# MoE unit stream re-ordered: small-job output units split around the large job's up units, with drain, transpose, gather and selection positions and one overlaid tile moved to match

A Trainium2 kernel in raw Bass, reviewed for correctness before it was run.

## The reference

~~~python
import jax, jax.numpy as jnp
from jax import lax
import numpy as np
D_MODEL = 1024
BATCH = 1
SEQ = 256
DEPTH = 2
N_A_LAYERS = DEPTH // 2
RET_HEADS = D_MODEL // 256
RET_DK = 256
RET_DV = 512
RET_CHUNK = 128
ATT_HEADS = D_MODEL // 128
ATT_HD = 128
MOBA_BLOCK = 256
MOBA_TOPK = 3
MOBA_QCHUNK = 16
D_FF = 2816
N_EXPERTS = 8
MOE_TOP_K = 2
D_FF_EXPERT = 3584
ALPHA = (2 * DEPTH) ** 0.25
BETA = (8 * DEPTH) ** -0.25
LN_EPS = 1e-5
GN_EPS = 1e-6
NEG_INF = -1e30
kernel_name = 'hybrid_retnet_moba_yoco_moe'
def layer_norm(x, g, b):
    xf = x.astype(jnp.float32)
    mu = jnp.mean(xf, -1, keepdims=True)
    var = jnp.mean(jnp.square(xf - mu), -1, keepdims=True)
    return ((xf - mu) * lax.rsqrt(var + LN_EPS) * g + b).astype(x.dtype)
def swiglu(x, w_in, w_out):
    gate, up = jnp.split(x @ w_in, 2, axis=-1)
    return (jax.nn.silu(gate) * up) @ w_out
def moe_swiglu(x, router, w_in, w_out):
    B, T, D = x.shape
    xt = x.reshape(B * T, D)
    logits = (xt @ router).astype(jnp.float32)
    top_v, top_i = lax.top_k(logits, MOE_TOP_K)
    top_w = jax.nn.softmax(top_v, axis=-1)
    gates = jnp.sum(jax.nn.one_hot(top_i, N_EXPERTS, dtype=jnp.float32) * top_w[..., None], axis=1)
    out = jnp.zeros_like(xt)
    for e in range(N_EXPERTS):
        out = out + gates[:, e:e + 1].astype(x.dtype) * swiglu(xt, w_in[e], w_out[e])
    return out.reshape(B, T, D)
def retention(x, w_in, gn_g, gn_b, w_out):
    B, T, _ = x.shape
    H, DK, DV, C = RET_HEADS, RET_DK, RET_DV, RET_CHUNK
    n = T // C
    q, k, v, g = jnp.split(x @ w_in, [H * DK, 2 * H * DK, 2 * H * DK + H * DV], axis=-1)
    def to_chunks(t, d):
        return t.astype(jnp.float32).reshape(B, n, C, H, d).transpose(1, 0, 3, 2, 4)
    qc = to_chunks(q, DK)
    kc = to_chunks(k * DK ** -0.5, DK)
    vc = to_chunks(v, DV)
    lg = jnp.log1p(-jnp.exp2(-5.0 - jnp.arange(H, dtype=jnp.float32)))
    i = jnp.arange(C)
    rel = i[:, None] - i[None, :]
    inner_decay = jnp.where(rel >= 0, jnp.exp(jnp.maximum(rel, 0) * lg[:, None, None]), 0.0)
    q_decay = jnp.exp((i + 1) * lg[:, None])[..., None]
    k_decay = jnp.exp((C - 1 - i) * lg[:, None])[..., None]
    chunk_decay = jnp.exp(C * lg)[:, None, None]
    def step(state, inp):
        qi, ki, vi = inp
        att = jnp.einsum('bhid,bhjd->bhij', qi, ki) * inner_decay
        y = (jnp.einsum('bhij,bhjv->bhiv', att, vi)
             + jnp.einsum('bhid,bhdv->bhiv', qi * q_decay, state))
        state = state * chunk_decay + jnp.einsum('bhjd,bhjv->bhdv', ki * k_decay, vi)
        return state, y
    s0 = jnp.zeros((B, H, DK, DV), jnp.float32)
    _, ys = lax.scan(step, s0, (qc, kc, vc))
    y = ys.transpose(1, 0, 3, 2, 4).reshape(B, T, H, DV)
    mu = jnp.mean(y, -1, keepdims=True)
    var = jnp.mean(jnp.square(y - mu), -1, keepdims=True)
    yn = ((y - mu) * lax.rsqrt(var + GN_EPS)).reshape(B, T, H * DV) * gn_g + gn_b
    return (jax.nn.silu(g) * yn.astype(x.dtype)) @ w_out
def shared_kv(h, kv_w):
    B, T, _ = h.shape
    k, v = jnp.split(h @ kv_w, 2, axis=-1)
    nb = -(-T // MOBA_BLOCK)
    pad = nb * MOBA_BLOCK - T
    def to_heads(t):
        t = t.reshape(B, T, ATT_HEADS, ATT_HD).transpose(0, 2, 1, 3)
        return jnp.pad(t, ((0, 0), (0, 0), (0, pad), (0, 0)))
    kp, vp = to_heads(k), to_heads(v)
    k_mean = kp.reshape(B, ATT_HEADS, nb, MOBA_BLOCK, ATT_HD).mean(axis=3)
    return kp, vp, k_mean
def moba_attention(x, w_q, w_out, kp, vp, k_mean):
    B, T, _ = x.shape
    H, HD, BL = ATT_HEADS, ATT_HD, MOBA_BLOCK
    nb = k_mean.shape[2]
    ks = min(MOBA_TOPK, nb)
    scale = HD ** -0.5
    slopes = jnp.exp2(-8.0 / H * (jnp.arange(H, dtype=jnp.float32) + 1.0))
    q = (x @ w_q).reshape(B, T, H, HD).transpose(0, 2, 1, 3)
    gate = jnp.einsum('bhtd,bhnd->bhtn', q, k_mean).astype(jnp.float32)
    qblk = jnp.arange(T) // BL
    past = jnp.arange(nb)[None, :] < qblk[:, None]
    _, sel = lax.top_k(jnp.where(past, gate, NEG_INF), ks)
    kb = kp.reshape(B, H, nb, BL, HD)
    vb = vp.reshape(B, H, nb, BL, HD)
    gather = jax.vmap(jax.vmap(lambda blocks, ix: blocks[ix]))
    offs = jnp.arange(BL)
    def attend(c):
        t0 = c * MOBA_QCHUNK
        blk = t0 // BL
        tq = t0 + jnp.arange(MOBA_QCHUNK)
        qc = lax.dynamic_slice_in_dim(q, t0, MOBA_QCHUNK, axis=2)
        ic = lax.dynamic_slice_in_dim(sel, t0, MOBA_QCHUNK, axis=2)
        kg, vg = gather(kb, ic), gather(vb, ic)
        sg = jnp.einsum('bhqd,bhqnkd->bhqnk', qc, kg).astype(jnp.float32) * scale
        kpos = ic[..., None] * BL + offs
        dist_g = (tq[None, None, :, None, None] - kpos).astype(jnp.float32)
        sg = sg - slopes[None, :, None, None, None] * dist_g
        sg = jnp.where((ic < blk)[..., None], sg, NEG_INF)
        ko = lax.dynamic_slice_in_dim(kp, blk * BL, BL, axis=2)
        vo = lax.dynamic_slice_in_dim(vp, blk * BL, BL, axis=2)
        so = jnp.einsum('bhqd,bhkd->bhqk', qc, ko).astype(jnp.float32) * scale
        opos = blk * BL + offs
        dist_o = (tq[:, None] - opos[None, :]).astype(jnp.float32)
        so = so - slopes[None, :, None, None] * dist_o[None, None]
        so = jnp.where((opos[None, :] <= tq[:, None])[None, None], so, NEG_INF)
        s_all = jnp.concatenate([sg.reshape(B, H, MOBA_QCHUNK, ks * BL), so], axis=-1)
        p = jax.nn.softmax(s_all, axis=-1).astype(vp.dtype)
        pg = p[..., :ks * BL].reshape(B, H, MOBA_QCHUNK, ks, BL)
        po = p[..., ks * BL:]
        return (jnp.einsum('bhqnk,bhqnkd->bhqd', pg, vg)
                + jnp.einsum('bhqk,bhkd->bhqd', po, vo))
    outs = lax.map(attend, jnp.arange(T // MOBA_QCHUNK))
    o = outs.transpose(1, 0, 3, 2, 4).reshape(B, T, H * HD)
    return o @ w_out
def setup_inputs(seed: int = 0) -> dict:
    key = jax.random.key(seed)
    ks = jax.random.split(key, 16)
    D = D_MODEL
    n_a = N_A_LAYERS
    n_b = DEPTH - n_a
    n_dense = (DEPTH + 1) // 2
    n_moe = DEPTH // 2
    qk_w = RET_HEADS * RET_DK
    v_w = RET_HEADS * RET_DV
    def nrm(k, shape, scale):
        return jax.random.normal(k, shape, jnp.float32) * scale
    x = nrm(ks[0], (BATCH, SEQ, D), 1.0)
    ln_g = 1.0 + nrm(ks[1], (DEPTH, 2, D), 0.02)
    ln_b = nrm(ks[2], (DEPTH, 2, D), 0.02)
    col_scale = jnp.concatenate([jnp.ones((2 * qk_w,), jnp.float32),
                                 jnp.full((v_w,), BETA, jnp.float32),
                                 jnp.ones((v_w,), jnp.float32)])
    ret_w_in = nrm(ks[3], (n_a, D, 2 * qk_w + 2 * v_w), D ** -0.5) * col_scale
    ret_gn_g = 1.0 + nrm(ks[4], (n_a, v_w), 0.02)
    ret_gn_b = nrm(ks[5], (n_a, v_w), 0.02)
    ret_w_out = nrm(ks[6], (n_a, v_w, D), BETA * v_w ** -0.5)
    kv_scale = jnp.concatenate([jnp.ones((D,), jnp.float32), jnp.full((D,), BETA, jnp.float32)])
    kv_w = nrm(ks[7], (D, 2 * ATT_HEADS * ATT_HD), D ** -0.5) * kv_scale
    moba_w_q = nrm(ks[8], (n_b, D, ATT_HEADS * ATT_HD), D ** -0.5)
    moba_w_out = nrm(ks[9], (n_b, ATT_HEADS * ATT_HD, D), BETA * D ** -0.5)
    ffn_w_in = nrm(ks[10], (n_dense, D, 2 * D_FF), D ** -0.5)
    ffn_w_out = nrm(ks[11], (n_dense, D_FF, D), BETA * D_FF ** -0.5)
    moe_router = nrm(ks[12], (n_moe, D, N_EXPERTS), D ** -0.5)
    moe_w_in = nrm(ks[13], (n_moe, N_EXPERTS, D, 2 * D_FF_EXPERT), D ** -0.5)
    moe_w_out = nrm(ks[14], (n_moe, N_EXPERTS, D_FF_EXPERT, D), BETA * D_FF_EXPERT ** -0.5)
    return {'x': x, 'ln_g': ln_g, 'ln_b': ln_b,
            'ret_w_in': ret_w_in, 'ret_gn_g': ret_gn_g, 'ret_gn_b': ret_gn_b, 'ret_w_out': ret_w_out,
            'kv_w': kv_w, 'moba_w_q': moba_w_q, 'moba_w_out': moba_w_out,
            'ffn_w_in': ffn_w_in, 'ffn_w_out': ffn_w_out,
            'moe_router': moe_router, 'moe_w_in': moe_w_in, 'moe_w_out': moe_w_out}
def reference(x, ln_g, ln_b, ret_w_in, ret_gn_g, ret_gn_b, ret_w_out, kv_w, moba_w_q, moba_w_out,
              ffn_w_in, ffn_w_out, moe_router, moe_w_in, moe_w_out):
    h = x
    kp = vp = k_mean = None
    for layer in range(DEPTH):
        if layer < N_A_LAYERS:
            mix = retention(h, ret_w_in[layer], ret_gn_g[layer], ret_gn_b[layer], ret_w_out[layer])
        else:
            j = layer - N_A_LAYERS
            mix = moba_attention(h, moba_w_q[j], moba_w_out[j], kp, vp, k_mean)
        h = layer_norm(ALPHA * h + mix, ln_g[layer, 0], ln_b[layer, 0])
        if layer % 2 == 0:
            f = swiglu(h, ffn_w_in[layer // 2], ffn_w_out[layer // 2])
        else:
            f = moe_swiglu(h, moe_router[layer // 2], moe_w_in[layer // 2], moe_w_out[layer // 2])
        h = layer_norm(ALPHA * h + f, ln_g[layer, 1], ln_b[layer, 1])
        if layer == N_A_LAYERS - 1:
            kp, vp, k_mean = shared_kv(h, kv_w)
    return h
_drawn_inputs = setup_inputs
def setup_inputs(seed=0):
    import zlib
    import numpy as np
    out = dict(_drawn_inputs(seed))
    spreads = {}
    factors = {'ret_gn_g': 7.605, 'ret_gn_b': 8.0}
    for name, (base, spread) in spreads.items():
        noise = np.random.default_rng([zlib.crc32(name.encode()), seed]).standard_normal(out[name].shape)
        drawn = base * np.exp(spread * noise) if base else spread * noise
        out[name] = __import__('jax').numpy.asarray(drawn.astype(out[name].dtype))
    for name, factor in factors.items():
        out[name] = (out[name] * factor).astype(out[name].dtype)
    return out
~~~

## The kernel before

This version passed the check below.

Parts that the change does not touch are left out, as marked.

~~~python
import math
from contextlib import ExitStack
import concourse.bass as bass
import concourse.mybir as mybir
ALU = mybir.AluOpType
ACT = mybir.ActivationFunctionType
AX = mybir.AxisListType
F32 = mybir.dt.float32
F32R = mybir.dt.float32r
U32 = mybir.dt.uint32
I32 = mybir.dt.int32
P = 128
BANK = 512
RAW = 6
SPLIT = 3
AHEAD = 3
UNIT = 2048
PIECES = 4
WARM = (10, 12)
ROUTER_WARM = (12, 3, 6, 3)
ALIGN = 512
LN_EPS, GN_EPS = 1e-5, 1e-6
NEVER = 3e38
def build(nc, x, ln_g, ln_b, ret_w_in, ret_gn_g, ret_gn_b, ret_w_out, kv_w, moba_w_q, moba_w_out,
          ffn_w_in, ffn_w_out, moe_router, moe_w_in, moe_w_out, out):
    _, SEQ, D = x.shape
    T = SEQ // P
    KD = D // P
    DEPTH = ln_g.shape[0]
    ALPHA = (2 * DEPTH) ** 0.25
    RH = D // 256
    VW = ret_w_out.shape[1]
    DV = VW // RH
    RIN = ret_w_in.shape[2]
    AH = D // P
    FF = ffn_w_out.shape[1]
    FB = 256
    NFB = FF // FB
    EX = moe_router.shape[2]
    EFF = moe_w_out.shape[2]
    NEB = EFF // BANK
    assert T == 2 and KD == 8 and DV == BANK and NFB % 2 == 1 and EX == 8
    U_RET_IN = 0
    U_RET_OUT = U_RET_IN + RIN // BANK * 2
    U_FFN = U_RET_OUT + VW // P // 2
    U_KVQ = U_FFN + 3 * NFB
    U_ATT_OUT = U_KVQ + 3 * D // BANK * 2
    U_MOE = U_ATT_OUT + KD // 2
    MRAW = 8
    MSPLIT = 4
    JOB_UNITS = 42
    JOBS = EX
    W = 2 * BANK
    BLOCK_UNITS = [4, 4, 4, 2]
    BIG_STREAM = [(part, b, q) for part, b in (("gate", 0), ("up", 0), ("gate", 1), ("out", 0), ("up", 1), ("gate", 2),
                                               ("out", 1), ("up", 2), ("gate", 3), ("up", 3), ("out", 2), ("out", 3))
                  for q in range(BLOCK_UNITS[b])]
    assert EFF == 3 * W + BANK and len(BIG_STREAM) == JOB_UNITS and U_MOE % SPLIT == 0 and JOB_UNITS % RAW == 0
    HALF = P // 2
    POSITION = [0, 4, 1, 5, 2, 6, 3, 7]
    FIRST_SMALL = 4
    SMALL = [position >= FIRST_SMALL for position in POSITION]
    BIGS, SMALLS = SMALL.count(False), SMALL.count(True)
    FIRST_KEY = 1 << 14
    assert not SMALL[0] and SMALL[-1]
    BIG_SILU = {3: (0, 0), 4: (0, 1), 11: (1, 0), 12: (1, 1), 23: (2, 0), 24: (2, 1), 33: (3, 0)}
    BIG_MUL = {7: (0, 0), 8: (0, 1), 19: (1, 0), 20: (1, 1), 31: (2, 0), 32: (2, 1), 35: (3, 0)}
    BIG_TURN = {8: (0, 0), 10: (0, 1), 20: (1, 0), 22: (1, 1), 32: (2, 0), 34: (2, 1), 37: (3, 0)}
    BIG_LO = {9: (0, 0), 11: (0, 1), 21: (1, 0), 23: (1, 1), 33: (2, 0), 35: (2, 1), 38: (3, 0)}
    def units_of(j, part, b):
        return [(j, part, b, q) for q in range(BLOCK_UNITS[b])]
    LAST = len(BLOCK_UNITS) - 1
    STREAM, START = [], {}
    for pair in range(JOBS // 2):
        for b in range(LAST + 1):
            big, small = 2 * pair, 2 * pair + 1
            end = pair == JOBS // 2 - 1 and b == LAST
            START[big, b] = len(STREAM)
            small_out = units_of(small, "out", b - 1) if b else units_of(small - 2, "out", LAST) if pair else []
            STREAM += units_of(big, "gate", b) + small_out[:2 if end else None] + units_of(big, "up", b)
            START[small, b] = len(STREAM)
            if b < LAST:
                STREAM += units_of(small, "gate", b) + units_of(big, "out", b) + units_of(small, "up", b)
            else:
                STREAM += units_of(small, "gate", b) + units_of(small, "up", b) + units_of(big, "out", b)
            if end:
                STREAM += small_out[2:] + units_of(small, "out", b)
    END = {(j, part, b): n for n, (j, part, b, q) in enumerate(STREAM)}
    assert len(STREAM) == len(set(STREAM)) == JOBS * JOB_UNITS
    BIG_BLOCKS = [(j, b) for j in range(0, JOBS, 2) for b in range(LAST + 1)]
    SMALL_BLOCKS = [(j + 1, b) for j, b in BIG_BLOCKS]
    BIG_HALVES = [(j, b, half) for j, b in BIG_BLOCKS for half in range(BLOCK_UNITS[b] // 2)]
    SILU_AT = {END[j, "gate", b] + half: (j, b, half) for j, b, half in BIG_HALVES}
    MUL_AT = {END[j, "up", b] + half: (j, b, half) for j, b, half in BIG_HALVES}
    TURN_AT = {END[j, "up", b] + 1 + 2 * half: (j, b, half) for j, b, half in BIG_HALVES}
    LO_AT = {END[j, "up", b] + 2 + 2 * half: (j, b, half) for j, b, half in BIG_HALVES}
    GATE_AT = {END[j, "gate", b]: (j, b) for j, b in SMALL_BLOCKS}
    GATE_TURN_AT = {END[j, "gate", b] + 2: (j, b) for j, b in SMALL_BLOCKS}
    UP_AT = {END[j, "up", b]: (j, b) for j, b in SMALL_BLOCKS}
    UP_TURN_AT = {END[j, "up", b] + 1: (j, b) for j, b in SMALL_BLOCKS}
    SMALL_MUL_AT = {END[j, "up", b] + 2: (j, b) for j, b in SMALL_BLOCKS}
    SMALL_HI_AT = {END[j, "up", b] + 2: (j, b) for j, b in SMALL_BLOCKS}
    SMALL_LO_AT = {END[j, "up", b] + 3: (j, b) for j, b in SMALL_BLOCKS}
    GATHER_AT = {START[j, b] + i: (pair, k) for pair in range(1, JOBS // 2)
                 for k, (j, b, i) in enumerate([(2 * pair - 2, 1, 5), (2 * pair - 2, 1, 7), (2 * pair - 2, 1, 9),
                                                (2 * pair - 1, 1, 5), (2 * pair - 1, 1, 7), (2 * pair - 1, 1, 9),
                                                (2 * pair - 2, 2, 5), (2 * pair - 2, 2, 7)])}
    SEL_AT = {START[j - j % 2, 2] + 1 + 3 * (j % 2): j for j in range(JOBS)}
    Y_AT = {END[j, "out", LAST] + j % 2: j for j in range(JOBS - 1)}
    SCATTER_AT = {END[j, "out", LAST] + (4 + 4 * t if SMALL[j] else 3 + 3 * t): (j, t) for j in range(JOBS - 2) for t in range(T)}
    SCATTER_AT.update({END[JOBS - 2, "out", LAST] + 3 + t: (JOBS - 2, t) for t in range(T)})
    ADD_AT = {n + 1: jt for n, jt in SCATTER_AT.items()}
    FIRST_GATHER = 5
    assert len(GATHER_AT) == KD * (JOBS // 2 - 1) and max(ADD_AT) == len(STREAM) and max(SMALL_LO_AT) < len(STREAM)
    QK_DRAINED = 4 + RH
    DR_XT = [0, QK_DRAINED + RH, QK_DRAINED + RH + 4, QK_DRAINED + RH + 14]
    FILLED_XT = [0, 4, 8, 12]
    ret_in = ret_w_in.rearrange("a (k p) n -> p (a k) n", p=P)
    ret_out = ret_w_out.rearrange("a (k p) n -> p (a k) n", p=P)
    kv_in = kv_w.rearrange("(k p) n -> p k n", p=P)
    q_in = moba_w_q.rearrange("a (k p) n -> p (a k) n", p=P)
    att_out = moba_w_out.rearrange("a (k p) n -> p (a k) n", p=P)
    ffn_in = ffn_w_in.rearrange("a (k p) n -> p (a k) n", p=P)
    ffn_out = ffn_w_out.rearrange("a (k p) n -> p (a k) n", p=P)
    moe_in = moe_w_in.rearrange("a e (k p) n -> p (a e k) n", p=P)
    moe_out = moe_w_out.rearrange("a e (k p) n -> p (a e k) n", p=P)
    router_in = moe_router.rearrange("a (k p) n -> p (a k) n", p=P)
    x_rows = x.rearrange("b (t p) d -> p (b t) d", p=P)
    out_rows = out.rearrange("b (t p) d -> p (b t) d", p=P)
    KVQ_DRAINED = DR_XT[2] + 4
    LAST_SUM = [U_FFN - 1, U_KVQ - 1, U_MOE - 1]
    IN_SLOTS = 24
    QK_UNITS = 8
    ctx = ExitStack()
    with ctx:
        def sem(name):
            return ctx.enter_context(nc.semaphore(name))
        map_at = [(nc.sbuf_base + 31) // 32 * 32]
        def place(name, shape, dt=F32, at=None):
            size = (math.prod(shape[1:]) * 4 + 31) // 32 * 32
            line = ALIGN if size >= ALIGN else 32
            start = (map_at[0] + line - 1) // line * line if at is None else at
            assert start + size <= nc.sbuf_usable_end, name
            if at is None:
                map_at[0] = start + size
            return nc.alloc_sbuf_tensor_at(name, shape, dt, offset=start), start
        raw, _ = place("raw", [P, RAW, UNIT])
        whi, _ = place("whi", [P, SPLIT, UNIT], F32R)
        wlo, _ = place("wlo", [P, SPLIT, UNIT], F32R)
        h, _ = place("h", [P, T, D])
        xT_hi, xT_at = place("xT_hi", [P, KD, SEQ], F32R)
        xT_lo, _ = place("xT_lo", [P, KD, SEQ], F32R)
        xT, _ = place("xT", [P, KD, SEQ], at=xT_at)
        ident, _ = place("ident", [P, P])
        eps, _ = place("eps", [P, 2])
        row_sum, _ = place("row_sum", [P, T])
        neg_mean, _ = place("neg_mean", [P, T])
        square_sum, _ = place("square_sum", [P, T])
        std, _ = place("std", [P, T])
        spare, _ = place("spare", [P, 1])
        rstd, _ = place("rstd", [P, T])
        router, _ = place("router", [P, KD, EX])
        iota_expert, _ = place("iota_expert", [P, EX])
        area = map_at[0]
        qkT, _ = place("qkT", [P, 2 * KD, SEQ])
        zT_hi, zT_at = place("zT_hi", [P, VW // P, SEQ], F32R)
        vals, vals_at = place("vals", [P, RH, T, DV])
        zT_lo, _ = place("zT_lo", [P, VW // P, SEQ], F32R, at=vals_at)
        gated, _ = place("gated", [P, RH, T, DV])
        decay, _ = place("decay", [P, RH, SEQ])
        attT, _ = place("attT", [P, 2, 3 * P])
        gn, _ = place("gn", [P, 2, 2, DV])
        normed, _ = place("normed", [P, T, DV])
        gstats, _ = place("gstats", [P, T, 6])
        gmv, _ = place("gmv", [P, T, 2])
        gstd, _ = place("gstd", [P, T])
        grstd, _ = place("grstd", [P, T])
        map_at[0] = area
        ln_gb, ln_gb_at = place("ln_gb", [P, 2, D])
        ones, _ = place("ones", [P, P])
        before, _ = place("before", [P, P])
        iota_slot, _ = place("iota_slot", [P, P])
        iota_twice, _ = place("iota_twice", [P, 2, HALF])
        merge, _ = place("merge", [P, HALF])
        key_low, _ = place("key_low", [P, EX])
        capacity, _ = place("capacity", [P, EX])
        key_limit, _ = place("key_limit", [P, EX])
        past, past_at = place("past", [P, T, SEQ])
        assert map_at[0] <= zT_at
        shared = map_at[0]
        centred, _ = place("centred", [P, T, D], at=shared)
        act2, _ = place("act2", [P, 2 * FB])
        hid2, _ = place("hid2", [P, 2 * FB])
        fT_hi, _ = place("fT_hi", [P, 2, 2, SEQ], F32R)
        fT_lo, _ = place("fT_lo", [P, 2, 2, SEQ], F32R)
        att_v, _ = place("att_v", [P, D // BANK, T, BANK])
        kqT, _ = place("kqT", [P, 2 * KD, SEQ])
        prob, _ = place("prob", [P, T, AH, SEQ])
        pT, _ = place("pT", [P, 2, 3 * P])
        neg_max, _ = place("neg_max", [P, T, AH])
        psum_p, _ = place("psum_p", [P, T, AH])
        inv_p, _ = place("inv_p", [P, T, AH])
        map_at[0] = shared
        h_hi, _ = place("h_hi", [P, T, D], F32R)
        h_lo, _ = place("h_lo", [P, T, D], F32R)
        xg_big = [place(f"xg_big{i}", [P, KD, 2, P], F32R, at=xT_at + i * 8192)[0] for i in range(2)]
        y_hi = [place(f"y_hi{i}", [P, D], F32R, at=xT_at + i * 8192)[0] for i in range(2)]
        y_lo = [place(f"y_lo{i}", [P, D], F32R, at=xT_at + i * 8192 + 4096)[0] for i in range(2)]
        ln_last, _ = place("ln_last", [P, 2, D], at=xT_at)
        whi_more, _ = place("whi_more", [P, UNIT], F32R, at=ln_gb_at)
        xg_again, _ = place("xg_again", [P, KD, 2, P], F32R, at=ln_gb_at)
        wlo_more, _ = place("wlo_more", [P, UNIT], F32R)
        xg_small = [place(f"xg_small{i}", [P, KD, P], F32R)[0] for i in range(2)]
        act4, act4_at = place("act4", [P, W])
        rows4, _ = place("rows4", [P, W], at=act4_at)
        act_small, _ = place("act_small", [P, BANK], at=past_at)
        gT_hi, gT_at = place("gT_hi", [P, 8, P], F32R)
        gT_last, _ = place("gT_last", [P, 8, P], F32R, at=gT_at)
        gT_lo, gT_lo_at = place("gT_lo", [P, 8, P], F32R)
        gT_small, gT_small_at = place("gT_small", [P, 8, P], F32R)
        y_hi_last, _ = place("y_hi_last", [P, D], F32R, at=gT_lo_at)
        y_lo_last, _ = place("y_lo_last", [P, D], F32R, at=gT_small_at)
        sel, _ = place("sel", [P, 2, T, 2 * P], F32R)
        selT = [place(f"selT{i}", [P, T * P], F32R)[0] for i in range(2)]
        logits, _ = place("logits", [P, T, EX])
        top, _ = place("top", [P, T, 8])
        top_i, _ = place("top_i", [P, T, 8], U32)
        top_f, _ = place("top_f", [P, 2, T])
        hot, _ = place("hot", [P, 2, T, EX])
        hot_w, _ = place("hot_w", [P, 2, T, EX])
        member, _ = place("member", [P, T, EX])
        two, _ = place("two", [P, 4, T])
        slot_expert, _ = place("slot_expert", [P, T, EX])
        gate_expert, _ = place("gate_expert", [P, T, EX])
        slot_of, _ = place("slot_of", [P, T, 2 * EX])
        gate_of, _ = place("gate_of", [P, T, 1 + EX])
        key, _ = place("key", [P, EX])
        key_sorted, _ = place("key_sorted", [P, EX])
        expert_at, _ = place("expert_at", [P, EX], U32)
        expert_f, _ = place("expert_f", [P, EX])
        is_at, _ = place("is_at", [P, EX, EX])
        by_position, _ = place("by_position", [P, T, EX, EX])
        excess, _ = place("excess", [P, EX])
        most, _ = place("most", [P, 1])
        over, _ = place("over", [P, 1], I32)
        more_raw, _ = place("more_raw", [P, MRAW - RAW, UNIT])
        ps = ctx.enter_context(nc.psum_tensor("ps", [P, 8, BANK], F32))
        landed = [sem(f"landed{i}") for i in range(MRAW)]
        first_piece = [sem(f"first_piece{i}") for i in range(PIECES - 1)]
        first_hi = sem("first_hi")
        first_lo = sem("first_lo")
        hi_done = sem("hi_done")
        lo_done = sem("lo_done")
        unit_used = sem("unit_used")
        x_landed = sem("x_landed")
        gn_landed = [sem(f"gn_landed{i}") for i in range(RH)]
        ln_landed = [sem(f"ln_landed{i}") for i in range(4)]
        router_landed = sem("router_landed")
        stored = sem("stored")
        zeroed = sem("zeroed")
        tables = sem("tables")
        rel_ready = sem("rel_ready")
        decay_exp = sem("decay_exp")
        decay_ready = sem("decay_ready")
        filled = sem("filled")
        act_drained = sem("act_drained")
        dve_drained = sem("dve_drained")
        score_done = sem("score_done")
        att_ready = sem("att_ready")
        silu_g = sem("silu_g")
        ret_y = sem("ret_y")
        gn_var = sem("gn_var")
        gn_std = sem("gn_std")
# ... lines 274 to 372 left out
        MOE_UNITS = JOBS * JOB_UNITS
        U_AGAIN = U_MOE + MOE_UNITS
# ... lines 375 to 380 left out
        def landings(slot, n):
            dense = len([u for u in range(U_MOE) if u % RAW == slot])
            return dense + len([i for i in range(n) if moe_slot(i) == slot])
        def moe_split(n):
            s = n % MSPLIT
# ... lines 386 to 390 left out
        def moe_source(part, b, q, e):
            if part == "out":
                return moe_out[:, bass.ds(e * (EFF // P) + 8 * b + 2 * q, 2), :], 2
            col = (part == "up") * EFF + b * W
            if b < 3:
                return moe_in[:, bass.ds(e * KD + 2 * q, 2), bass.ds(col, W)], 2
# ... lines 397 to 411 left out
        def gT_small_of(j, b):
            return gT_last if (j, b) == (JOBS - 1, LAST) else gT_small
        GATHERS = gathers(JOBS // 2)
        BIG_COPIES = KD * (JOBS // 2 - 1)
        block = ctx.enter_context(nc.Block())
        @block.sync
        def _(sp):
# ... lines 419 to 453 left out
            for pair in range(AH // 2):
                for i, w in enumerate((kv_in, q_in)):
                    load_unit(sp, U_KVQ + 2 + 2 * pair + i, 0, w[:, 0:KD, pair * FB:(pair + 1) * FB], KD)
            value_units(10, 1)
# ... lines 458 to 465 left out
            experts = {0: 0}
            for n, (j, part, b, q) in enumerate(STREAM):
                if n == RAW:
                    sp.wait_ge(h_ready, T * 2 + 1)
# ... lines 470 to 491 left out
        def _(pool):
            def load_gn(head):
                cols = slice(head * DV, (head + 1) * DV)
                for n, w in enumerate((ret_gn_g, ret_gn_b)):
                    pool.dma_start(gn[:, head % 2, n, :], w[0:1, cols].partition_broadcast(P)
                                   ).then_inc(gn_landed[head], 16)
            def load_ln(n):
                for k, w in enumerate((ln_g, ln_b)):
                    pool.dma_start((ln_last if n == 3 else ln_gb)[:, k, :], w[n // 2:n // 2 + 1, n % 2, :].partition_broadcast(P)
                                   ).then_inc(ln_landed[n], 16)
# ... lines 502 to 553 left out
            for n in (1, 2):
                pool.wait_ge(h_ready, T * n)
                load_ln(n)
            def select(q, t, small, position):
                if small:
                    dst, table = sel[:, q % 2, t, P:2 * P], iota_twice[:, :, :].rearrange("p a n -> p (a n)")
                else:
                    dst, table = sel[:, q % 2, t, 0:P], iota_slot[:, :]
                pool.tensor_scalar(dst, table, slot_of[:, t, position:position + 1], None,
                                   ALU.is_equal).then_inc(sel_ready, 1)
            pool.wait_ge(slots_ready, 1)
            for pair in range(1, JOBS // 2):
                if pair >= 2:
                    pool.wait_ge(selT_done, 2 * pair - 2)
                for t in range(T):
                    for j in (2 * pair, 2 * pair + 1):
                        select(pair, t, SMALL[j], POSITION[j])
            pool.wait_ge(unit_used, U_MOE + END[JOBS - 2, "up", 1] + 1)
            load_ln(3)
        @block.scalar
        def _(act):
# ... lines 575 to 666 left out
            def drain_fT(b, buf=0):
                if b is None:
                    act.wait_ge(fT_done, 1)
                    nc.scalar.activation(fT_hi[:, buf], bank(2, 2), ACT.Copy).then_inc(fT_hi_done, 1)
# ... lines 671 to 674 left out
            def ffn_pair(r, first=False, last=False):
                for half in range(2):
                    u, b = U_FFN + 2 + 3 * half, 2 * r + half + 1
                    split_hi(act, u + AHEAD, r)
                    drain_fT(None if first and half == 0 else b - 1)
                    unit_done(act, u, r)
                    nc.scalar.activation(act2[:, :], ps[:, 6 * (1 - half), :], ACT.Silu).then_inc(f_silu, 1)
# ... lines 682 to 778 left out
            def big_drains(n):
                if n in SILU_AT:
                    j, b, half = SILU_AT[n]
                    moe_unit_done(END[j, "gate", b])
                    if blocks(j, b) > 1:
                        act.wait_ge(up_turned, blocks(j, b) - 1)
                    silu_gate(half)
                if n in TURN_AT:
                    j, b, half = TURN_AT[n]
                    act.wait_ge(big_turned, 7 * (j // 2) + 2 * b + half + 1)
                    hidden_hi(half, turn_bank(j, b, half))
            def small_drains(n):
                if n in GATE_TURN_AT:
                    j, b = GATE_TURN_AT[n]
                    w = BLOCK_UNITS[b] * P
                    act.wait_ge(gate_turned, blocks(j, b))
                    if blocks(j, b) > 1:
                        act.wait_ge(small_lo, blocks(j, b) - 1)
                    nc.scalar.activation(act_small[:, 0:w], ps[:, 0, 0:w], ACT.Silu).then_inc(small_silu, 1)
                if n in SMALL_HI_AT:
                    j, b = SMALL_HI_AT[n]
                    c = 2 * BLOCK_UNITS[b]
                    moe_unit_done(n)
# ... lines 802 to 827 left out
            for n in range(MOE_UNITS):
# ... lines 829 to 831 left out
                small_drains(n)
                if n in SEL_AT:
                    copy_selT(SEL_AT[n], 3)
                if n in (1, 5):
                    if n == 1:
# ... lines 837 to 877 left out
        def _(dve):
# ... lines 879 to 894 left out
            def drain_columns(u, dst, at, scale):
                unit_done(dve, u, 0)
                nc.vector.tensor_scalar(dst, bank(at, 2), scale, None, ALU.mult).then_inc(dve_drained, 1)
            def norm_mean(n, t):
                if n < 3:
# ... lines 900 to 903 left out
                    then(nc.vector.scalar_tensor_tensor(out=h[:, t, :], in0=h[:, t, :], scalar=ALPHA,
                                                        in1=ps[:, 2 + 2 * t:4 + 2 * t, :].rearrange("p b n -> p (b n)"),
                                                        op0=ALU.mult, op1=ALU.add, accum_out=row_sum[:, t:t + 1]))
                nc.vector.tensor_scalar(neg_mean[:, t:t + 1], row_sum[:, t:t + 1], -1.0 / D, None,
                                        ALU.mult).then_inc(ln_mean, 1)
                dve.wait_ge(ln_mean, T * n + t + 1)
# ... lines 910 to 1006 left out
            def drain_fT(b, buf=0):
                if b is None:
                    dve.wait_ge(fT_hi_done, 1)
                    lo_of(fT_lo[:, buf], bank(2, 2), fT_hi[:, buf]).then_inc(fT_lo_done, 1)
# ... lines 1011 to 1014 left out
            def ffn_pair(r, first=False, last=False):
                for half in range(2):
                    u, b = U_FFN + 2 + 3 * half, 2 * r + half + 1
                    split_lo(dve, u + AHEAD, r)
                    drain_fT(None if first and half == 0 else b - 1)
                    unit_done(dve, u + 1, r)
                    dve.wait_ge(f_silu, b + 1)
# ... lines 1022 to 1057 left out
            def probabilities(pair):
                dve.wait_ge(p_exp, 2 * T * (pair + 1))
                then(nc.vector.reciprocal(inv_p[:, :, 2 * pair:2 * pair + 2], psum_p[:, :, 2 * pair:2 * pair + 2]))
                for t in range(T):
                    for head in (2 * pair, 2 * pair + 1):
                        p = prob[:, t, head, 0:P * (t + 1)]
                        ins = nc.vector.tensor_scalar(p, p, inv_p[:, t, head:head + 1], None, ALU.mult)
                ins.then_inc(p_ready, 1)
            def copy_pT(head):
# ... lines 1067 to 1109 left out
            def experts_of(t):
# ... lines 1111 to 1114 left out
                for k in range(2):
                    ins = nc.vector.tensor_scalar(hot[:, k, t, :], iota_expert[:, :], top_f[:, k, t:t + 1], None,
                                                  ALU.is_equal)
                then(ins)
# ... lines 1119 to 1136 left out
            for t in range(T):
                slots(t)
                nc.vector.tensor_scalar(sel[:, 0, t, 0:P], iota_slot[:, :], slot_expert[:, t, 0:1], None,
                                        ALU.is_equal).then_inc(sel_first, 1)
            for g in (1, 3):
# ... lines 1142 to 1169 left out
            def see_excess():
                then(nc.vector.tensor_tensor(excess[:, :], key_sorted[:, :], key_limit[:, :], ALU.subtract))
                then(nc.vector.tensor_reduce(most[:, :], excess[:, :], AX.X, ALU.max))
                nc.vector.tensor_scalar(over[:, :], most[:, :], 0.0, None, ALU.is_ge).then_inc(over_ready, 1)
            def weigh_experts():
                dve.wait_ge(gap_exp, 1)
                then(nc.vector.tensor_scalar(two[:, 2, :], two[:, 1, :], 1.0, None, ALU.add))
                then(nc.vector.reciprocal(two[:, 2, :], two[:, 2, :]))
                then(nc.vector.tensor_tensor(two[:, 3, :], two[:, 1, :], two[:, 2, :], ALU.mult))
# ... lines 1179 to 1181 left out
            def place_gates():
                then(to_positions(gate_of[:, :, 1:1 + EX], gate_expert))
                then(nc.vector.tensor_copy(gate_of[:, :, 0:1], gate_of[:, :, 1 + POSITION[-1]:2 + POSITION[-1]]))
            def add_scattered(scatters, t, gate, row_sums=None, at=6):
                dve.wait_ge(scattered, scatters + t + 1)
                nc.vector.scalar_tensor_tensor(out=h[:, t, :], in0=ps[:, at:at + 2, :].rearrange("p b n -> p (b n)"),
                                               scalar=gate, in1=h[:, t, :],
                                               op0=ALU.mult, op1=ALU.add, accum_out=row_sums).then_inc(summed, 1)
            def hidden_lo(half, at):
# ... lines 1191 to 1194 left out
            def big_drains(n):
                if n in LO_AT:
                    j, b, half = LO_AT[n]
                    dve.wait_ge(big_hi, 7 * (j // 2) + 2 * b + half + 1)
                    hidden_lo(half, turn_bank(j, b, half))
                if n in MUL_AT:
                    j, b, half = MUL_AT[n]
                    dve.wait_ge(unit_used, U_MOE + END[j, "up", b] + 1)
                    dve.wait_ge(big_silu, 7 * (j // 2) + 2 * b + half + 1)
                    times_up(half)
            def small_drains(n):
                if n in SMALL_LO_AT:
                    j, b = SMALL_LO_AT[n]
                    c = 2 * BLOCK_UNITS[b]
                    gT = gT_small_of(j, b)
                    dve.wait_ge(small_hi, blocks(j, b))
                    lo_of(gT[:, 0:c, HALF:P], act_small[:, 0:c * HALF].rearrange("p (c n) -> p c n", c=c),
                          gT[:, 0:c, 0:HALF]).then_inc(small_lo, 1)
                if n in SMALL_MUL_AT:
                    j, b = SMALL_MUL_AT[n]
                    w = BLOCK_UNITS[b] * P
                    dve.wait_ge(small_silu, blocks(j, b))
# ... lines 1217 to 1224 left out
            for n in range(MOE_UNITS + 1):
# ... lines 1226 to 1229 left out
                elif n == 2:
                    for t in range(T):
                        nc.vector.tensor_scalar(sel[:, 0, t, P:2 * P], iota_twice[:, :, :].rearrange("p a n -> p (a n)"),
                                                slot_of[:, t, POSITION[1]:POSITION[1] + 1], None,
                                                ALU.is_equal).then_inc(sel_second, 1)
                elif n == START[0, 1] + 4:
                    weigh_experts()
                elif n == START[0, 1] + 6:
                    place_gates()
                elif n == START[0, 2] + 4:
                    see_excess()
                if n - 1 in Y_AT:
# ... lines 1242 to 1254 left out
            with dve.If(more > 0):
                with dve.Fori(0, JOBS) as p:
# ... lines 1257 to 1259 left out
                    for t in range(T):
                        nc.vector.tensor_scalar(sel[:, 0, t, 0:P], iota_slot[:, :], slot_of[:, t, bass.ds(EX + p, 1)],
                                                None, ALU.is_equal).then_inc(sel_again, 1)
                    for i in range(AHEAD):
                        again_lo(p, i)
# ... lines 1265 to 1285 left out
        def _(pe):
# ... lines 1287 to 1356 left out
            def out_product_end(units, chunks, next_stage, chunks_ready):
                for t in range(T):
                    for u, (a_hi, a_lo) in zip(units, chunks):
                        if t == 0:
                            unit_ready(u)
                            if u == units[-1]:
                                pe.wait_ge(*chunks_ready)
                        elif u == units[-1] and len(units) > 2:
                            transposes_x(next_stage, 0)
                        elif u == units[-1]:
                            out_product_tile(u, t, a_hi, a_lo, False, False, (0,))
                            transposes_x(next_stage, 0)
                        halves = (1,) if t == 1 and u == units[-1] and len(units) == 2 else (0, 1)
                        last = out_product_tile(u, t, a_hi, a_lo, False, u == units[-1], halves)
                        if t == 1:
# ... lines 1372 to 1501 left out
            def transposes_p(head):
                pe.wait_ge(p_ready, head // 2 + 1)
                for c, piece in enumerate((prob[:, 0, head, 0:P], prob[:, 1, head, 0:P], prob[:, 1, head, P:SEQ])):
                    last = pe.transpose(ps[:, 6 + head % 2, c * P:(c + 1) * P], piece, ident[:, :])
                last.then_inc(pT_done, 1)
# ... lines 1507 to 1566 left out
            def gather_step(k, dst, chosen, w):
                for s, src in enumerate((h_hi, h_lo)):
                    for t in range(T):
                        last = pe.matmul(dst[:, s * w:(s + 1) * w], src[:, t, k * P:(k + 1) * P], chosen[:, t, 0:w],
# ... lines 1571 to 1604 left out
            def big_product(part, b, q, x, hi, lo):
# ... lines 1606 to 1612 left out
                else:
                    for k, half, col in pieces(b, q):
                        w = slice(col, col + BANK)
                        last = passes(ps[:, 2 * (part == "up") + half, :], x[:, k, 0, :], x[:, k, 1, :],
                                      hi[:, w], lo[:, w], k == 0, k == KD - 1)
                last.then_inc(unit_used, 1)
# ... lines 1619 to 1623 left out
            def big_unit(n):
                j, part, b, q = STREAM[n]
                if q == 0 and part == "gate":
                    if b == 0 and j > 0:
                        pe.wait_ge(big_copied, KD * (j // 2))
                    if blocks(j, b) > 1:
                        pe.wait_ge(small_silu, blocks(j, b) - 1)
                        pe.wait_ge(gate_copied, 7 * (j // 2) + 2 * b)
                    if gathered_by(START[j, b]):
                        pe.wait_ge(small_copied, gathered_by(START[j, b]))
                if q == 0 and part == "up" and blocks(j, b) > 1:
                    pe.wait_ge(small_mul, blocks(j, b) - 1)
                    pe.wait_ge(up_copied, 7 * (j // 2) + 2 * b)
# ... lines 1637 to 1644 left out
            def big_turn(n):
                if n in TURN_AT:
                    j, b, half = TURN_AT[n]
                    pe.wait_ge(big_mul, 7 * (j // 2) + 2 * b + half + 1)
                    hidden_turn(half, turn_bank(j, b, half))
# ... lines 1650 to 1652 left out
            def small_unit(n):
                j, part, b, q = STREAM[n]
                hi, lo = moe_split(n)
                if q == 0 and part == "gate":
                    pe.wait_ge(big_silu, halves(j, b))
                    if b == 0:
                        pe.wait_ge(small_copied, gathers(j // 2 + 1) if j > 1 else 2)
                    elif gathered_by(START[j, b]):
                        pe.wait_ge(small_copied, gathered_by(START[j, b]))
                if q == 0 and part == "up":
                    if b == LAST:
                        pe.wait_ge(big_mul, halves(j, b))
# ... lines 1665 to 1677 left out
                else:
                    for k, half, col in pieces(b, q):
                        last = both(ps[:, 2 * (part == "up") + half, :], xg_small[j // 2 % 2][:, k, :],
                                    hi[:, col:col + BANK], lo[:, col:col + BANK], k == 0, k == KD - 1)
                last.then_inc(unit_used, 1)
# ... lines 1683 to 1687 left out
            def small_turn(n):
                if n in GATE_TURN_AT:
                    j, b = GATE_TURN_AT[n]
                    pe.wait_ge(gate_copied, halves(j, b))
                    turn_merged(rows4, 0, 2 * BLOCK_UNITS[b]).then_inc(gate_turned, 1)
# ... lines 1693 to 1707 left out
            for n in range(MOE_UNITS):
                if n < 4:
                    pe.wait_ge((first_act, first_dve)[n % 2], n // 2 + 1)
                if n == 4:
                    pe.wait_ge(experts_sorted, 1)
                if SMALL[STREAM[n][0]]:
                    small_unit(n)
                else:
# ... lines 1716 to 1720 left out
                if n in SCATTER_AT:
# ... lines 1722 to 1726 left out
                    scatter(t, selT[j % 2], y_hi[j // 2 % 2], y_lo[j // 2 % 2], scatter_bank(j, t))
                if n in SEL_AT:
                    j = SEL_AT[n]
                    if SMALL[j]:
                        pe.wait_ge(selT_ready, j)
# ... lines 1732 to 1738 left out
            with pe.If(more > 0):
                with pe.Fori(0, JOBS) as p:
# ... lines 1741 to 1749 left out
                    turn_sel(sel[:, 0, :, 0:P], 7)
                    big = BIGS + p
                    for i in range(JOB_UNITS):
                        part, b, q = BIG_STREAM[i]
                        if q == 0 and part == "gate":
                            pe.wait_ge(big_silu, 7 * big + 2 * b)
                        if q == 0 and part == "up":
                            pe.wait_ge(big_mul, 7 * big + 2 * b)
                        if part == "out" and q % 2 == 0:
                            pe.wait_ge(big_lo, 7 * big + 2 * b + q // 2 + 1)
                        pe.wait_ge(lo_done, U_AGAIN + i + 1 + JOB_UNITS * p)
                        big_product(part, b, q, xg_again, whi[:, i % SPLIT, :], wlo[:, i % SPLIT, :])
                        if i in BIG_TURN:
                            b, half = BIG_TURN[i]
                            pe.wait_ge(big_mul, 7 * big + 2 * b + half + 1)
                            pe.wait_ge(big_lo, 7 * big + 2 * b + half)
                            hidden_turn(half, 6)
            jobs = JOBS * more
# ... lines 1768 to 1771 left out
_INS = ['x', 'ln_g', 'ln_b', 'ret_w_in', 'ret_gn_g', 'ret_gn_b', 'ret_w_out', 'kv_w', 'moba_w_q', 'moba_w_out',
        'ffn_w_in', 'ffn_w_out', 'moe_router', 'moe_w_in', 'moe_w_out']
def kernel(**inputs):
# ... lines 1775 to 1779 left out
    for name in _INS:
        a = np.ascontiguousarray(inputs[name])
        arrays[f"in_{name}"] = a
        args.append(nc.dram_tensor(f"in_{name}", a.shape, mybir.dt.from_np(a.dtype), kind="ExternalInput").ap())
    args.append(nc.dram_tensor("out_h", inputs["x"].shape, F32, kind="ExternalOutput").ap())
# ... lines 1785 to 1788 left out
~~~

## The change

The MoE phase pairs a large and a small job and walks one static list of weight units. The change spreads the small job's output units to both sides of the large job's up units. In the last block it places them between the large up units and the small gate units, so that PE always has independent matmuls while ACT and DVE drain, multiply and split the hidden rows. The transposes, multiplies and hi/lo splits are then moved to the earliest useful units, and the gathers and selection transposes follow the new layout. `gT_last` moves to the unused upper half of `gT_hi`, so the last small hidden can be written while the last large output units still run.

~~~diff
--- before.py
+++ after.py
@@ -76,37 +76,40 @@
             big, small = 2 * pair, 2 * pair + 1
             end = pair == JOBS // 2 - 1 and b == LAST
             START[big, b] = len(STREAM)
             small_out = units_of(small, "out", b - 1) if b else units_of(small - 2, "out", LAST) if pair else []
-            STREAM += units_of(big, "gate", b) + small_out[:2 if end else None] + units_of(big, "up", b)
-            START[small, b] = len(STREAM)
+            mid = len(small_out) // 2
             if b < LAST:
+                STREAM += units_of(big, "gate", b) + small_out[:mid] + units_of(big, "up", b) + small_out[mid:]
+                START[small, b] = len(STREAM)
                 STREAM += units_of(small, "gate", b) + units_of(big, "out", b) + units_of(small, "up", b)
             else:
+                STREAM += units_of(big, "gate", b) + units_of(big, "up", b) + small_out[:mid if end else None]
+                START[small, b] = len(STREAM)
                 STREAM += units_of(small, "gate", b) + units_of(small, "up", b) + units_of(big, "out", b)
             if end:
-                STREAM += small_out[2:] + units_of(small, "out", b)
+                STREAM += small_out[mid:] + units_of(small, "out", b)
     END = {(j, part, b): n for n, (j, part, b, q) in enumerate(STREAM)}
     assert len(STREAM) == len(set(STREAM)) == JOBS * JOB_UNITS
     BIG_BLOCKS = [(j, b) for j in range(0, JOBS, 2) for b in range(LAST + 1)]
     SMALL_BLOCKS = [(j + 1, b) for j, b in BIG_BLOCKS]
     BIG_HALVES = [(j, b, half) for j, b in BIG_BLOCKS for half in range(BLOCK_UNITS[b] // 2)]
     SILU_AT = {END[j, "gate", b] + half: (j, b, half) for j, b, half in BIG_HALVES}
     MUL_AT = {END[j, "up", b] + half: (j, b, half) for j, b, half in BIG_HALVES}
-    TURN_AT = {END[j, "up", b] + 1 + 2 * half: (j, b, half) for j, b, half in BIG_HALVES}
-    LO_AT = {END[j, "up", b] + 2 + 2 * half: (j, b, half) for j, b, half in BIG_HALVES}
+    TURN_AT = {END[j, "up", b] + 2 + half: (j, b, half) for j, b, half in BIG_HALVES}
+    LO_AT = {END[j, "up", b] + 3 + half: (j, b, half) for j, b, half in BIG_HALVES}
     GATE_AT = {END[j, "gate", b]: (j, b) for j, b in SMALL_BLOCKS}
-    GATE_TURN_AT = {END[j, "gate", b] + 2: (j, b) for j, b in SMALL_BLOCKS}
+    GATE_TURN_AT = {END[j, "gate", b] + 1: (j, b) for j, b in SMALL_BLOCKS}
     UP_AT = {END[j, "up", b]: (j, b) for j, b in SMALL_BLOCKS}
     UP_TURN_AT = {END[j, "up", b] + 1: (j, b) for j, b in SMALL_BLOCKS}
-    SMALL_MUL_AT = {END[j, "up", b] + 2: (j, b) for j, b in SMALL_BLOCKS}
-    SMALL_HI_AT = {END[j, "up", b] + 2: (j, b) for j, b in SMALL_BLOCKS}
-    SMALL_LO_AT = {END[j, "up", b] + 3: (j, b) for j, b in SMALL_BLOCKS}
+    SMALL_MUL_AT = {END[j, "up", b] + 1: (j, b) for j, b in SMALL_BLOCKS}
+    SMALL_HI_AT = {END[j, "up", b] + 1: (j, b) for j, b in SMALL_BLOCKS}
+    SMALL_LO_AT = {END[j, "up", b] + 2: (j, b) for j, b in SMALL_BLOCKS}
     GATHER_AT = {START[j, b] + i: (pair, k) for pair in range(1, JOBS // 2)
-                 for k, (j, b, i) in enumerate([(2 * pair - 2, 1, 5), (2 * pair - 2, 1, 7), (2 * pair - 2, 1, 9),
+                 for k, (j, b, i) in enumerate([(2 * pair - 2, 1, 6), (2 * pair - 2, 1, 8), (2 * pair - 2, 1, 9),
                                                 (2 * pair - 1, 1, 5), (2 * pair - 1, 1, 7), (2 * pair - 1, 1, 9),
-                                                (2 * pair - 2, 2, 5), (2 * pair - 2, 2, 7)])}
-    SEL_AT = {START[j - j % 2, 2] + 1 + 3 * (j % 2): j for j in range(JOBS)}
+                                                (2 * pair - 2, 2, 6), (2 * pair - 2, 2, 8)])}
+    SEL_AT = {START[j - j % 2, 2] + 1 + 2 * (j % 2): j for j in range(JOBS)}
     Y_AT = {END[j, "out", LAST] + j % 2: j for j in range(JOBS - 1)}
     SCATTER_AT = {END[j, "out", LAST] + (4 + 4 * t if SMALL[j] else 3 + 3 * t): (j, t) for j in range(JOBS - 2) for t in range(T)}
     SCATTER_AT.update({END[JOBS - 2, "out", LAST] + 3 + t: (JOBS - 2, t) for t in range(T)})
     ADD_AT = {n + 1: jt for n, jt in SCATTER_AT.items()}
@@ -214,9 +217,9 @@
         act4, act4_at = place("act4", [P, W])
         rows4, _ = place("rows4", [P, W], at=act4_at)
         act_small, _ = place("act_small", [P, BANK], at=past_at)
         gT_hi, gT_at = place("gT_hi", [P, 8, P], F32R)
-        gT_last, _ = place("gT_last", [P, 8, P], F32R, at=gT_at)
+        gT_last, _ = place("gT_last", [P, 4, P], F32R, at=gT_at + 4 * P * 4)
         gT_lo, gT_lo_at = place("gT_lo", [P, 8, P], F32R)
         gT_small, gT_small_at = place("gT_small", [P, 8, P], F32R)
         y_hi_last, _ = place("y_hi_last", [P, D], F32R, at=gT_lo_at)
         y_lo_last, _ = place("y_lo_last", [P, D], F32R, at=gT_small_at)
~~~

## The check

The check is the build for the chip, then a run in the instruction-level simulator with its race detector on. The run must end, and the outputs must be finite and agree with the reference within bounds. The ways it can end:

A. it passes
B. a data race: two accesses to the same memory (SBUF, PSUM or DRAM) that nothing orders, a PSUM bank conflict among them
C. a semaphore race: a wait that different increments can meet, or an increment or clear that is not ordered with a wait and can change what the wait sees
D. deadlock or hang: instructions wait on each other for ever, whether the build finds the cycle, the simulator stops, or the run times out
E. NaN or inf turns up in an output or on the way
F. wrong values: finite, but they differ from the reference by more than the check allows
G. a read of memory that was never written or still holds another tile's data, or an access out of bounds
H. the build refuses the kernel: no space, an operand or instruction that the hardware rules do not allow, or a check of the builder such as low-precision accumulation
I. the chip stops the program with an error

## The review, before the run

**Stream.** The new pair 0 is b0 0–19, b1 20–43, b2 44–67 and b3 68–81. Pairs 1 and 2 take 84 units each and pair 3 takes 86, so the total is 336 = 8·42. `max(ADD_AT)` is 335+1 = 336 and `max(SMALL_LO_AT)` is 331. The eight gather keys per pair are distinct (pair 0: 26, 28, 29, 37, 39, 41, 50, 52). The asserts hold.

**Large hidden path.** In b1, up ends at 29, MUL runs at 29 and 30, TURN at 31 and 32, LO at 32 and 33, and out starts at 36. In pair 0 b0 these are 7; 7, 8; 9, 10; 10, 11; 12. In b3 they are 71; 71; 73; 74; 80. Each turn waits on `big_mul`. No turn falls after the unit that needs it.

**act4/rows4 overlay.** The small gate copy comes at END gate, at the tightest END up+4 (pair 0 b0: 11, last turn 10). The last turn is at END up+3 or earlier, so PE order covers it. The next silu waits `up_turned`.

**Small hidden path.** The gate turn at END+1 waits `gate_copied`. In b3 it falls on the first up unit (78), before the up copy at 79. Turn, multiply and hi now share n = END up+1. PE runs unit n, then the turn, then DVE multiplies, then ACT writes hi. ACT's `moe_unit_done(n)` needs only unit n, whose split was made four iterations earlier, so there is no cycle. Lo follows one iteration later, and the first small out unit comes at least three units after that.

**Large up in b3.** Up now starts at 70 and waits `small_mul`, which DVE produces at iteration 68. That needs the SiLU placed at 60 and the turn at PE 68, so it closes.

**gT_small.** Block b−1's small out units all precede small gate b, so the hi write cannot overtake them. The exception is the end of pair 3, where units 332–333 still read `gT_small`; `gT_small_of` selects `gT_last` there.

**gT_last.** Hi is now written after unit 330, while large out unit 331 still reads `gT_hi`. The last block has two out units of two chunks, so it reads chunks 0–3. `gT_last` is `[P, 4, P]` at byte 2048, exactly chunks 4–7, and c = 2·2 = 4. Their last reader was b2's large out at 314–315. This shift is required and correct.

**y and xg_big overlay.** Job 1's output now ends at 91, y is copied at 92, and scatters run at 95 and 99. Job 0's scatters were at 84 and 87. The next gather into that pair of buffers is at 110. The `ln_last` load waits for unit 281; job 5's last scatter is at 267.

**PSUM accumulation.** Splitting the small out units only interleaves matmuls of other banks, provided out sums, gate and up keep separate banks as before. The sum order within each group is unchanged, so the numerics do not move.

**Doubtful places.**
- Selection transposes use bank 3 (`copy_selT(SEL_AT[n], 3)`), which is also an up bank. The second was at START+4 with up at +8; now it is at +3 with up at +6. At distance four the `lo_done` chain alone ordered ACT's copy before up, if ACT makes the hi of up's first unit after that copy. At distance three it does not, because ACT makes that unit's hi in the iteration before the one that copies. An explicit `selT_ready` wait in the unshown part of `big_unit` is needed. The visible code favours explicit waits, even redundant ones such as `up_copied`, so it is likely there. This place deserves the least trust.
- Gathers at START+8 and +9 are now adjacent. The second must wait for the first one's copies. The old spacing of two also needed an explicit wait, so one should exist.
- Job 1's second scatter moves from 95 to 99, into the large out units 96–99. This is safe if it uses the small job's own freed banks, next needed at 108. The text of `scatter_bank` is not shown.
- Job 0's second scatter at 87 now lands on the first up unit. It is safe unless it uses the up banks.

Chances: A 0.70, B 0.13, C 0.02, D 0.06, E 0.01, F 0.05, G 0.01, H 0.01, I 0.01.

Forecast: A

## The result

The version passed the check. It also gave the right result on a Trainium2 chip.

## An earlier try

An earlier version of this change failed with a data race:

~~~text
RaceCondition: Single-core race (core 0)
WRITE(gT_last_119) without proper synchronization with prior op READ(gT_hi_118) which is PE instruction #6988, but this WRITE is only synchronized with PE instructions through #6983.
Prior Instruction I-16573 :  PE Matmult out=[dt.float32@ps_set+2560:[[4096, 128], [1, 512]]] in=[dt.float32r@wlo_more_112_set+512:[[2048, 128], [1, 512]], dt.float32r@gT_hi_118_set+256:[[1024, 128], [1, 128]]] start_tensor_calc=False stop_tensor_calc=False tile_size=(128, 128) tile_position=(0, 0) 
Current Instruction I-6895 : ACT Activation wait:S[small_mul]>=16 out=[dt.float32r@gT_last_119_set:[[1024, 128], [128, 4], [1, 64]]] in=[dt.float32@act_small_117_set:[[512, 128], [1, 256]], 0, 1, 0] func=ActivationFunctionType.Copy  update:S[small_hi]++1
~~~

From that version to this one:

~~~diff
--- before.py
+++ after.py
@@ -212,19 +212,19 @@
         ln_last, _ = place("ln_last", [P, 2, D], at=xT_at)
         whi_more, _ = place("whi_more", [P, UNIT], F32R, at=ln_gb_at)
         xg_again, _ = place("xg_again", [P, KD, 2, P], F32R, at=ln_gb_at)
         wlo_more, _ = place("wlo_more", [P, UNIT], F32R)
         xg_small = [place(f"xg_small{i}", [P, KD, P], F32R)[0] for i in range(2)]
         act4, act4_at = place("act4", [P, W])
         rows4, _ = place("rows4", [P, W], at=act4_at)
         act_small, _ = place("act_small", [P, BANK], at=past_at)
         gT_hi, gT_at = place("gT_hi", [P, 8, P], F32R)
-        gT_last, _ = place("gT_last", [P, 8, P], F32R, at=gT_at)
+        gT_last, _ = place("gT_last", [P, 4, P], F32R, at=gT_at + 4 * P * 4)
         gT_lo, gT_lo_at = place("gT_lo", [P, 8, P], F32R)
         gT_small, gT_small_at = place("gT_small", [P, 8, P], F32R)
         y_hi_last, _ = place("y_hi_last", [P, D], F32R, at=gT_lo_at)
         y_lo_last, _ = place("y_lo_last", [P, D], F32R, at=gT_small_at)
         sel, _ = place("sel", [P, 2, T, 2 * P], F32R)
         selT = [place(f"selT{i}", [P, T * P], F32R)[0] for i in range(2)]
         logits, _ = place("logits", [P, T, EX])
         top, _ = place("top", [P, T, 8])
         top_i, _ = place("top_i", [P, T, 8], U32)
~~~

## Which parts matter

Each of these was run through the same check:

- the change without its part at lines 80 to 87 (from `STREAM += units_of(big, "gate", b) + small_out[:2 if end else None] + `) of the kernel before: passed the check
- the change without its part at lines 95 to 108 (from `TURN_AT = {END[j, "up", b] + 1 + 2 * half: (j, b, half) for j, b, half`) of the kernel before: passed the check
- the change without its part at lines 218 to 218 (from `gT_last, _ = place("gT_last", [P, 8, P], F32R, at=gT_at)`) of the kernel before: failed with a data race ("RaceCondition: Single-core race (core 0) / WRITE(gT_last_119) without proper synchronization with prior op READ(gT_hi_118) which is PE instruction #6988, but this WRITE is only synchronized with PE instructions through #6983. / Prior Instruction I-16573 :  PE Matmult out=[dt.float32@ps_set+2560:[[4096, 128], [1, 512]]] in=[dt.float32r@wlo_more_112_set+512:[[2048, 128], [1, 512]], dt.float32r@gT_hi_118_set+256:[[1024, 128], [1, 128]]] start_tensor_calc=False stop_tensor_calc=False tile_size=(128, 128) tile_position=(0, 0) ")

## Why

The run with the third part left out, and the earlier try, settle which line carries the change: the overlay of `gT_last`.

**gT_last on gT_hi.** The last pair's final block runs large gate 320–321, large up 322–323, two small out units 324–325, small gate 326–327, small up 328–329, large out 330–331. Then come small out 332–333 and 334–335. `SMALL_HI_AT` is now `END[j, "up", b] + 1`, so ACT writes the last small hidden in iteration 330. Its `moe_unit_done(n)` covers unit 330 but not unit 331.

Unit 331 is the second large out unit of that block and reads chunks 2 and 3 of `gT_hi`. With `gT_last` placed at `gT_at`, ACT writes chunks 0–3 under that read.

The race message agrees. The write waits `S[small_mul]>=16`, the last of 16 small blocks. The read starts at element 256, chunk 2, with weights from `wlo_more`. That fits 331 % 4 = 3, if `wlo_more` is the fourth split slot.

Before the change the write came at `+ 2`, iteration 331, so the same wait covered both large out units and the full overlay was ordered.

The new line is `place("gT_last", [P, 4, P], F32R, at=gT_at + 4 * P * 4)`. It starts at byte 2048 of a 4096-byte row and holds four chunks of 512 bytes, exactly chunks 4–7. The small block needs c = 2·2 = 4 chunks. The last reads of chunks 4–7 are the large out units of block 2, 314 and 315, well before 330.

A small slip would undo it. An offset of `4 * P`, elements instead of bytes, would cover chunks 1–4 and meet the reads of unit 331 again (not run).

**Selection transposes and up bank 3.** The second one sits at START+3 and large up starts at START+6. The run without the position part gives a harder case: the old `+ 3 * (j % 2)` puts it at START+4 in the new stream, two units before up, and that run passed. So the order does not hang on a distance of three. The line that gives it is not shown.

**Stream order and positions.** Each was left out alone and both runs passed, so neither needs the other. Much of the order that is shown comes from counted semaphores keyed to block and half, such as `pe.wait_ge(big_mul, 7 * (j // 2) + 2 * b + half + 1)` and `act.wait_ge(big_turned, ...)`. These waits name the work they need, not a place in the list, though a stage placed after the unit that needs it would still hang. The PSUM groups keep their order of matmuls, so the sums do not move.

**Large up before the small out units in the last block.** `pe.wait_ge(small_mul, blocks(j, b) - 1)` stands before up. For pair 0 up starts at 70, while the multiply is placed at 68 and needs the SiLU placed at 60 (`small_silu`) and the transpose at 68. The waiter comes after what it waits for, so there is no cycle.

**act4 and rows4.** The small gate copy into `rows4` comes no earlier than END up+4, and the last large turn out of `act4` is at END up+3 or before.

**Not settled.** The lines that order adjacent gathers at START+8 and +9, and the body of `scatter_bank`, are left out; only the passing runs speak for them. Whether the checked data entered the `more > 0` branch is not shown. No run put the old `SMALL_HI_AT` together with the old `gT_last` into the new stream; the kernel before has both with the old stream and passed. In the new stream the tie between those two is read from the code and the race message.

## On a chip

The chip run gave the right result, but one run does not explore every timing between PE, ACT and DVE. The Trainium skill's PSUM page says that two engines in one bank and quadrant at the same time raise an error and can corrupt data, so the banks now used at shorter distances rest on their waits rather than on that run.

## The review in hindsight

The forecast was right. The step that decided it was "Hi is now written after unit 330, while large out unit 331 still reads `gT_hi`", followed by the count of chunks: 0–3 read, 4–7 free since 314–315. The earlier try failed at exactly that pair of accesses, so "This shift is required and correct" is confirmed by that failing run and by the passing one.

One step was not proved. The review gave its least trust to the bank 3 transposes and stated "At distance four the `lo_done` chain alone ordered ACT's copy before up". That rests on lines not shown. The run without the position part puts them only two units apart and passed, so the order does not depend on that distance. The review did infer that an explicit wait was likely and kept its forecast.

The gathers at adjacent units and the second scatter of job 1 were closed only on conditions. The version passes, but the shown code still does not prove them.

## What to carry to other kernels

When a write is moved one step earlier in a static schedule, check every buffer that shares its bytes under another name: the wait that used to cover the last reader may now stop one unit short. Count which chunks the remaining readers touch and whether a free part of the buffer is large enough, in bytes. After a reordering of the list, check for each wait keyed to a block and half that what it waits for can still come before the waiter on every engine, and that it still covers every access it must order; order that only follows from distance must be counted again.
